# A change to a kernel

A Trainium2 kernel in raw Bass. Each change is traced through the code before it is run; then its result is given, and at the end why.

## The inputs

From the reference program:

~~~python
D_MODEL = 1024
BATCH = 1
SEQ = 2048
DEPTH = 2
DEC_BATCH = 8
DEC_SEQ = 1
PAST_LEN = 2048
PAGE_SIZE = 128
N_HEADS = 16
HEAD_DIM = 64
N_KV_HEADS = 4
Q_PER_KV = N_HEADS // N_KV_HEADS
IDX_HEADS = 8
IDX_DIM = 64
IDX_SCALE = (IDX_HEADS * IDX_DIM) ** -0.5
TOPK_MAX = 256
ROPE_THETA = 500000.0
ROPE_FRACTION = 4
Q_BLOCK = 128
ATTN_SIZES = (N_HEADS * HEAD_DIM, N_KV_HEADS * HEAD_DIM, N_KV_HEADS * HEAD_DIM,
              IDX_HEADS * IDX_DIM, IDX_DIM, IDX_HEADS)
ATTN_PROJ = sum(ATTN_SIZES)
ATTN_SPLITS = tuple(int(s) for s in np.cumsum(ATTN_SIZES)[:-1])
D_RNN = D_MODEL
RG_BLOCKS = 8
RG_BLOCK_W = D_RNN // RG_BLOCKS
CONV_W = 4
RG_C = 8.0
N_GROUPS = 4
EXPERTS_PER_GROUP = 8
N_EXPERTS = N_GROUPS * EXPERTS_PER_GROUP
TOPK_IN_GROUP = 2
D_EXPERT = 256
MOE_BLOCK = 128
N_ATTN = (DEPTH + 1) // 2
N_REC = DEPTH // 2
EPS = 1e-6
kernel_name = 'dsa_rglru_hier_moe_adaln_step'
~~~

The reference program's inputs, by name, type and shape:

~~~text
x_prompt: float32 [1, 2048, 1024]
x_sample: float32 [8, 1, 1024]
cache_k: float32 [1, 160, 128, 4, 64]
cache_v: float32 [1, 160, 128, 4, 64]
cache_kidx: float32 [1, 160, 128, 64]
state_h: float32 [1, 8, 1024]
state_conv: float32 [1, 8, 3, 1024]
page_table: int32 [8, 16]
c_prompt: float32 [1, 1024]
c_sample: float32 [8, 1024]
ada_w: float32 [2, 1024, 6144]
ada_b: float32 [2, 6144]
norm_mix_g: float32 [2, 1024]
norm_ffn_g: float32 [2, 1024]
norm_final_g: float32 [1024]
attn_w_in: float32 [1, 1024, 2120]
attn_w_out: float32 [1, 1024, 1024]
rec_w_in: float32 [1, 1024, 2048]
rec_conv_w: float32 [1, 4, 1024]
rec_conv_b: float32 [1, 1024]
rec_w_a: float32 [1, 8, 128, 128]
rec_b_a: float32 [1, 1024]
rec_w_x: float32 [1, 8, 128, 128]
rec_b_x: float32 [1, 1024]
rec_lambda: float32 [1, 1024]
rec_w_out: float32 [1, 1024, 1024]
moe_w_group: float32 [2, 1024, 4]
moe_b_group: float32 [2, 4]
moe_w_expert: float32 [2, 1024, 32]
moe_b_expert: float32 [2, 32]
moe_w1: float32 [2, 32, 1024, 512]
moe_w2: float32 [2, 32, 256, 1024]
~~~

## The kernel

This version passes the check below. Parts that the changes do not touch are left out, as marked.

~~~python
import math
from contextlib import ExitStack
import concourse.bass as bass
import numpy as np
from concourse import mybir
F32 = mybir.dt.float32
BF16 = mybir.dt.bfloat16
I32 = mybir.dt.int32
ALU = mybir.AluOpType
ACT = mybir.ActivationFunctionType
AX = mybir.AxisListType
P = 128
D = 1024
KC = D // P
SEQ = 2048
NT = SEQ // P
# ... lines 17 to 20 left out
H, DH, NKV = 16, 64, 4
GQ = H // NKV
IH, IDIM = 8, 64
IDX_SCALE = float((IH * IDIM) ** -0.5)
TOPK = 256
ROT = DH // 4
# ... lines 27 to 35 left out
NB = -(-(2 * NTOK) // BLK) + NE
NPAIR = -(-NB // 2)
MIN_BLOCKS = 2 * -(-(2 * NTOK) // (2 * BLK))
NBR = 2 * NPAIR + 2
# ... lines 40 to 45 stand in the diff
        self.whole_run, self.pool_dma = whole_run, pool_dma
    def __enter__(self):
        return self
    def __call__(self, name):
# ... lines 50 to 71 left out
def two_by_two(eng, body):
    with eng.Fori(0, NT // 2) as j:
        body(j * 2, 0, P)
        body(j * 2 + 1, 1, P)
    body(NT, 0, NS)
def with_next(eng, body):
    body(0, 0, P, P)
    body(1, 1, P, P)
    with eng.Fori(1, NT // 2 - 1) as j:
        body(j * 2, 0, P, P)
        body(j * 2 + 1, 1, P, P)
    body(NT - 2, 0, P, P)
    body(NT - 1, 1, P, NS)
    body(NT, 0, NS, 0)
def rows_of(prompt, sample, t, rows):
    return prompt[bass.ds(t * P, P)] if rows == P else sample[0:NS]
def phase_modulation(nc, T):
    with ExitStack() as ctx, Semaphores(nc, T["whole_run"]) as sems:
        def sb(name, shape, dt=F32):
            return ctx.enter_context(nc.sbuf_tensor("modulation_" + name, shape, dt))
# ... lines 92 to 99 left out
        pair = T["V1"][:, :, :, :].rearrange("p t n d -> p (t n d)").rearrange("p (u k c) -> p u k c", u=2, k=KC)
        slab = [pair[:, 0], pair[:, 1], T["KT"][:, :, :].rearrange("p n s -> p (n s)").rearrange("p (k c) -> p k c", k=KC), slab3[:, :, :]]
# ... lines 102 to 111 left out
        with nc.Block() as block:
# ... lines 113 to 125 left out
            def _(pool):
# ... lines 127 to 131 left out
                pool.affine_select(out=ident[:, :], in_=ident[:, :], compare_op=ALU.not_equal, fill=1.0,
# ... lines 133 to 187 left out
    for half in range(2):
# ... lines 189 to 191 left out
def phase_project(nc, T):
    with ExitStack() as ctx, Semaphores(nc, T["whole_run"], ("out_done0", "out_done1")) as sems:
        def sb(name, shape, dt=F32):
            return ctx.enter_context(nc.sbuf_tensor("project_" + name, shape, dt))
# ... lines 196 to 221 left out
        with nc.Block() as block:
            @block.sync
            def _(sp):
                load_modulation(sp, T, 0, 1, gain[:, 0], gain[:, 1], mod_in)
                load_modulation(sp, T, 0, 0, shift[:, 0], shift[:, 1], mod_in)
                sp.dma_start(rope[:, 0:NT], T["rope"][0:SEQ].rearrange("(t p) r -> p t r", p=P)).then_inc(mod_in, 16)
                sp.dma_start(rope[0:NS, NT], T["rope"][SEQ:SEQ + NS]).then_inc(mod_in, 16)
# ... lines 229 to 234 left out
            def _(pool):
                pool.memset(V1[:, :, :, DH:P], 1.0).then_inc(v_copied, 1)
# ... lines 237 to 242 left out
                def store(t, b, rows):
                    pool.wait_ge(roped, t + 1)
                    if rows == P:
                        pool.tensor_copy(V1[:, bass.ds(t, 1), :, 0:DH],
                                         proj[:, b:b + 1, C_V:C_QI].rearrange("p a (n d) -> p a n d", d=DH)).then_inc(v_copied, 1)
# ... lines 248 to 261 left out
                pool.wait_ge(v_copied, 1 + NT)
                for b in range(2):
                    pool.wait_ge(out_done[b], 16 * 6 * (NT // 2 + 1 - b))
            @block.scalar
            def _(act):
# ... lines 267 to 275 left out
                def keep_keys(t):
                    act.wait_ge(k_turned, 2 + t + 1)
                    act.activation(KT[:, :, bass.ds(t * P, P)], psK[:, 0:2, :], ACT.Copy).then_inc(kT_copied, 1)
                    for half in range(2):
                        act.activation(kiT[half * DH:(half + 1) * DH, bass.ds(t * P, P)], psK[0:DH, 2, :],
# ... lines 281 to 301 left out
            def _(dve):
# ... lines 303 to 315 left out
                def body(t, b, rows, ahead):
# ... lines 317 to 319 left out
                    for c0, nh, r0 in ((0, H + NKV, 0), (C_QI, IH + 1, H + NKV)):
                        head = proj[0:rows, b, c0:c0 + nh * DH].rearrange("p (h d) -> p h d", d=DH)
# ... lines 322 to 336 left out
            def _(pe):
# ... lines 338 to 348 left out
                def turn_keys(t, b):
# ... lines 350 to 353 left out
                    pe.transpose(psK[0:DH, 2, :], proj[:, b, C_KI:C_WI], ident[:, :]).then_inc(k_turned, 1)
# ... lines 355 to 369 left out
def cum(per, t):
    return sum(per[:t])
def phase_attend(nc, T):
    with ExitStack() as ctx, Semaphores(nc, T["whole_run"], ("y_out",)) as sems:
        def sb(name, shape, dt=F32):
            return ctx.enter_context(nc.sbuf_tensor("attend_" + name, shape, dt))
# ... lines 376 to 378 left out
        KTb = sb("KTb", [P, NKV // 2, SEQ], BF16)
        w_out = sb("w_out", [P, KC, D])
        gate = sb("gate", [P, D])
        identb4 = sb("identb4", [P, GQ, P], BF16)
        causal = sb("causal", [P, P])
        q_rows = sb("q_rows", [P, D])
# ... lines 385 to 391 stand in the diff
        count = sb("count", [P, 1])
        step = sb("step", [P, 1], I32)
        cand = sb("cand", [P, 1], I32)
        balance = sb("balance", [P, 1])
        other = sb("other", [P, 1], I32)
        passed = sb("passed", [P, SEQ], BF16)
        hide = sb("hide", [P, SEQ], BF16)
# ... lines 399 to 404 stand in the diff
        oT = sb("oT", [P, KC, P])
        total = sb("total", [P, KC, P])
        x = sb("x", [P, D])
        y = sb("y", [P, D])
        big = ctx.enter_context(nc.psum_tensor("attend_big", [P, 4, 512], F32))
        aux = ctx.enter_context(nc.psum_tensor("attend_aux", [P, 2, 512], F32))
        turned = aux[:, :, :].rearrange("p a (k q) -> p (a k) q", q=P)
        po = ctx.enter_context(nc.psum_tensor("attend_po", [P, 2, 512], F32))
        (const_in, q_in, qi_in, x_in, q_turned, qT_ready, qTb_ready, qi_turned, qiT_ready, unit_filled, maxed, negmax_done,
         diag_done, dotted, relud, summed, scaled, hidden, st_filled, exped, pv_done, o_copied, o_normed,
         projected, y_copied, y_done, y_out, consts, spare) = (sem(n) for n in (
             "const_in", "q_in", "qi_in", "x_in", "q_turned", "qT_ready", "qTb_ready", "qi_turned", "qiT_ready", "unit_filled",
             "maxed", "negmax_done", "diag_done", "dotted", "relud", "summed", "scaled", "hidden", "st_filled",
# ... lines 418 to 424 stand in the diff
        I = [IH * c for c in CUTS]
        S = [NKV * (t + 1) for t in TILE]
        PIECES = 37
        def steps():
            return range(-3, NT + 1)
        def there(m):
            return 0 <= m < NT
        def slots(i):
            return S[i] // 2 if there(i) else 1
        def share_of(n, s, first, last):
            if not first <= s < last:
                return range(0)
            s, of = s - first, last - first
# ... lines 438 to 445 stand in the diff
                return range(0)
            weight = [1] if n == 1 else [2 if k < middle(i) else 1 for k in range(n - 1)] + [0]
            if n > 8:
                weight[n - 2] = 0
            done, of = sum(weight[:s]), sum(weight)
            return range(PIECES * done // of, PIECES * (done + weight[s]) // of)
        def normal_at(i, s):
            if middle(i) <= 2:
                return range(5) if s == min(1, middle(i)) else range(0)
            return share_of(5, s, 1, middle(i))
        def pairs_at(i, s):
            return share_of(I[i + 3] // 2, s, middle(i), slots(i)) if there(i + 3) else range(0)
        def piece(m, k):
            j, rest = divmod(k, 2 * CUTS[m])
            c, half = divmod(rest, 2)
            h = 2 * j + half
            earlier = k - 1 if half else k - 2 * CUTS[m] + 1
            return h, slice(512 * c, min(512 * c + 512, L[m])), earlier
        def all_chosen(m):
            return L[m] <= TOPK
        def by_act(m):
            return L[m] >= 1024
        def asked_of(m):
            return 31 * sum(by_act(k) for k in range(m))
        def rows_of_half(half):
            return slice(half * DH, half * DH + DH)
        threshold = cand[:, 0:1].bitcast(F32)
        def rows_at(m):
            return slice(TILE[m] * P, TILE[m] * P + P)
        with nc.Block() as block:
            @block.sync
            def _(sp):
# ... lines 478 to 484 left out
                for i in steps():
                    if there(i + 3) and i + 3 > 0:
# ... lines 487 to 489 left out
                    if there(i + 2) and i + 2 > 0:
# ... lines 491 to 493 left out
                    if there(i - 1):
# ... lines 495 to 497 left out
            def _(pool):
                pool.memset(causal[:, :], 0.0).then_inc(consts, 1)
                pool.wait_ge(consts, 1)
                pool.affine_select(out=causal[:, :], in_=causal[:, :], compare_op=ALU.is_ge, fill=MASKED,
                                   base=0, pattern=[[-1, P]], channel_multiplier=1).then_inc(consts, 1)
                for n in range(GQ):
# ... lines 504 to 520 stand in the diff
                        pool.wait_ge(st_filled, sum(S[:m - 1]))
                    for half in range(2):
                        pool.drain()
                        pool.tensor_copy(half_hide[rows_of_half(half), m % 2, half, 0:L[m]], hide[rows_of_half(half), 0:L[m]]).then_inc(split_done, 1)
                def spread_maxima(m):
                    pool.wait_ge(crossed, 2 * (m + 1))
                    for half in range(2):
                        r = rows_of_half(1 - half)
                        pool.drain()
                        pool.tensor_tensor(half_bias[r, m % 2, half, :, :], identb4[r, 0:1, (1 - half) * DH:(2 - half) * DH].broadcast_to([DH, H, DH]),
                                           othermax[r, :].rearrange("p (h a) -> p h a", a=1).broadcast_to([DH, H, DH]), ALU.mult).then_inc(diag_done, 1)
                def residual(m):
# ... lines 533 to 537 left out
                    pool.wait_ge(x_in, 16 * (m + 1))
                    pool.tensor_tensor(y[:, :], y[:, :], x[:, :], ALU.add).then_inc(y_done, 1)
                    pool.wait_ge(y_done, m + 1)
                    pool.sem_inc(spare, 1)
# ... lines 542 to 551 stand in the diff
                        spread_maxima(i + 1)
                    if there(i - 1):
                        residual(i - 1)
                    if there(i + 2):
                        narrow(i + 2)
                pool.wait_ge(y_out, 16 * NT)
# ... lines 558 to 564 stand in the diff
                        act.wait_ge(st_filled, g + 1)
                        act.wait_ge(pv_done, g + 1)
                        act.activation(PT[:, g % 4, :], big[:, g % 4, :], ACT.Exp).then_inc(exped, 1)
                def copy_out(i, j):
                    for n in range(2):
                        act.wait_ge(pv_done, 4 + sum(S[:i]) + (j + 1) * S[i] // 2 - (1 - n))
                        heads = po[:, n, :].rearrange("p (h q) -> p h q", q=P)
                        at = (2 * j + n) * GQ // 2
                        for half in range(2):
                            for dst, a in ((oT, 0), (total, DH)):
                                act.activation(dst[half * DH:(half + 1) * DH, at:at + GQ // 2, :],
                                               heads[a:a + DH, half:GQ:2, :], ACT.Copy).then_inc(o_copied, 1)
                def take_projection(i):
                    for half in range(2):
# ... lines 579 to 581 left out
                        act.activation(y[:, half * 512:half * 512 + 512], aux[:, half, :], ACT.Copy).then_inc(y_copied, 1)
                def take_index_queries(m):
                    act.wait_ge(qi_turned, m + 1)
                    act.activation(qiT[:, :, :], aux[:, 0, :].rearrange("p (k q) -> p k q", q=P), ACT.Copy).then_inc(qiT_ready, 1)
                def rectify(m, pair):
                    for k in (2 * pair, 2 * pair + 1):
                        n = sum(I[:m]) + k
                        h, keys, earlier = piece(m, k)
                        act.wait_ge(dotted, n + 1)
                        act.wait_ge(summed, n + 1)
                        act.activation(relu[:, k % 4, 0:keys.stop - keys.start], aux[:, k % 2, 0:keys.stop - keys.start], ACT.Relu).then_inc(relud, 1)
                def weigh(m, r):
                    act.wait_ge(asked, asked_of(m) + r + 1)
                    act.activation(passed[:, 0:L[m]], score[:, m % 2, 0:L[m]], ACT.Sign, bias=threshold,
                                   accum_out=balance[:, :]).then_inc(balanced, 1)
                def take_queries(m):
                    act.wait_ge(q_turned, m + 1)
                    for half in range(2):
                        for r in range(2):
                            src = turned[half * DH:(half + 1) * DH].rearrange("p (j r c) q -> p r j c q", r=2, c=2)
                            dst = qT[r * DH:(r + 1) * DH, m % 3].rearrange("p (j c f) q -> p f j c q", c=2, f=2)
                            act.activation(dst[:, half], src[:, r], ACT.Copy, scale=DH ** -0.5).then_inc(qT_ready, 1)
                for i in steps():
                    for s in range(slots(i)):
                        if there(i):
                            exponentials(i, s)
                        if s == 0 and there(i - 1):
                            copy_out(i - 1, 1)
                        if s == middle(i):
                            if there(i - 1):
                                take_projection(i - 1)
                            if there(i):
                                copy_out(i, 0)
                            if there(i + 3):
                                take_index_queries(i + 3)
                        for pair in pairs_at(i, s):
                            rectify(i + 3, pair)
                        if there(i + 2) and by_act(i + 2):
                            for r in pieces_at(i, s):
                                if r < 31:
                                    weigh(i + 2, r)
                    if there(i + 2):
                        take_queries(i + 2)
            @block.vector
# ... lines 626 to 637 stand in the diff
                        dve.drain()
                        if m:
                            dve.wait_ge(diag_done, 2 * m)
                        for half in range(2):
                            dve.tensor_copy(othermax[rows_of_half(1 - half), :], negmax[rows_of_half(half), :]).then_inc(crossed, 1)
                def normalise(i, part):
                    dve.wait_ge(o_copied, 16 * (i + 1))
                    if part < 4:
                        dve.reciprocal(total[:, 2 * part:2 * part + 2, :], total[:, 2 * part:2 * part + 2, :])
                    else:
                        dve.drain()
                        dve.tensor_tensor(oT[:, :, :], oT[:, :, :], total[:, :, :], ALU.mult).then_inc(o_normed, 1)
                def scale_weights(m):
                    dve.wait_ge(qi_in, 16 * (m + 1))
                    dve.tensor_scalar(wi[:, :], qi_rows[:, 512:520], IDX_SCALE, None, ALU.mult).then_inc(scaled, 1)
                    dve.drain()
                def add_up(m, pair):
                    n0 = sum(I[:m])
                    for k in (2 * pair, 2 * pair + 1):
                        h, keys, earlier = piece(m, k)
                        dst, part = score[:, m % 2, keys], relu[:, k % 4, 0:keys.stop - keys.start]
                        dve.wait_ge(relud, n0 + k + 1)
                        if h == 0:
                            dve.tensor_scalar(dst, part, wi[:, 0:1], None, ALU.mult).then_inc(summed, 1)
                        else:
                            dve.wait_ge(summed, 4 + n0 + earlier + 1)
                            dve.scalar_tensor_tensor(dst, part, wi[:, h:h + 1], dst, ALU.mult, ALU.add).then_inc(summed, 1)
                    if 2 * pair + 2 == I[m]:
                        dve.drain()
                        dve.tensor_tensor(score[:, m % 2, L[m] - P:L[m]], score[:, m % 2, L[m] - P:L[m]], causal[:, :], ALU.add)
                def counted(m, bound, op):
                    dve.drain()
                    dve.tensor_scalar(passed[:, 0:L[m]], score[:, m % 2, 0:L[m]], bound, 0.0, op, ALU.add, accum_out=count[:, :])
                    dve.drain()
                def search_with_act(m, r):
# ... lines 673 to 677 left out
                    elif r < 32:
                        bit = 31 - r
                        dve.wait_ge(balanced, asked_of(m) + r)
                        dve.tensor_scalar(step[:, :], balance[:, :], 2 * TOPK - 1.0 - L[m], float(1 << bit), ALU.is_lt, ALU.mult)
# ... lines 682 to 706 left out
                def search(m, r):
                    if r > 32:
                        finish_search(m, r - 33)
                    elif all_chosen(m):
                        return
                    elif by_act(m):
                        search_with_act(m, r)
                    elif r == 32:
                        return
                    elif r == 0:
                        counted(m, 0.0, ALU.is_ge)
                        dve.tensor_scalar(step[:, :], count[:, :], TOPK - 0.5, -1.0, ALU.is_lt, ALU.mult)
                        dve.drain()
                        dve.tensor_scalar(cand[:, :], step[:, :], 1 << 30, None, ALU.bitwise_xor)
                    else:
                        bit = 31 - r
                        counted(m, threshold, ALU.is_ge)
                        dve.tensor_scalar(step[:, :], count[:, :], TOPK - 0.5, float(1 << bit), ALU.is_lt, ALU.mult)
                        dve.drain()
                        dve.scalar_tensor_tensor(cand[:, :], step[:, :], (1 << bit) >> 1, cand[:, :],
                                                 ALU.bitwise_xor, ALU.bitwise_xor)
                def finish_search(m, part):
                    w = L[m]
                    out, at = hide[:, 0:w], score[:, m % 2, 0:w]
                    if all_chosen(m):
# ... lines 732 to 745 stand in the diff
                    elif part == 1:
                        dve.drain()
                        dve.tensor_tensor_scan(passed[:, 0:w], out, out, count[:, 0:1], ALU.add, ALU.bypass)
                    elif part == 2:
                        dve.drain()
                        dve.scalar_tensor_tensor(out, passed[:, 0:w], 0.0, out, ALU.is_gt, ALU.mult)
                    else:
                        dve.drain()
# ... lines 754 to 777 stand in the diff
                def biased(i, k):
                    n, b = place_of(i, k)
                    g = sum(S[:i]) + k
                    pe.wait_ge(exped, g + 1)
                    bank = big[:, g % 4, :].rearrange("p (a q) -> p a q", a=GQ)
                    keys = slice(b * P, (b + 1) * P)
                    for half in range(2):
                        pe.matmul(bank[:, :, half * DH:half * DH + DH], half_hide[:, i % 2, half, keys],
                                  half_bias[:, i % 2, half, n * GQ:(n + 1) * GQ, :].rearrange("p a q -> p (a q)"), start=(half == 0), stop=False)
                def scored_by_keys(i, k):
                    n, b = place_of(i, k)
                    g = sum(S[:i]) + k
                    r = slice(n % 2 * DH, n % 2 * DH + DH)
                    pe.matmul(big[:, g % 4, :], KT[r, n // 2, b * P:(b + 1) * P],
                              qT[r, i % 3, n // 2 * GQ:(n // 2 + 1) * GQ, :].rearrange("p a q -> p (a q)"),
                              start=False, stop=True).then_inc(st_filled, 1)
                def with_values(i, k):
                    n, b = place_of(i, k)
                    g = sum(S[:i]) + k
                    pe.wait_ge(exped, 4 + g + 1)
# ... lines 798 to 813 stand in the diff
                        pe.wait_ge(y_copied, 2 * i)
                    else:
                        pe.wait_ge(const_in, 16 * (KC + 2))
                    pe.wait_ge(o_normed, i + 1)
                    for half in range(2):
                        for k in range(KC):
                            last = pe.matmul(aux[:, half, :], oT[:, k, :], w_out[:, k, half * 512:half * 512 + 512],
                                             start=(k == 0), stop=(k == KC - 1))
                        last.then_inc(projected, 1)
                def aux_is_read(i):
                    pe.wait_ge(maxed, 2 + sum(U[:max(i + 2, 0)]))
                    if i > 0:
                        pe.wait_ge(y_copied, 2 * i)
                def turn_index_queries(m):
                    pe.wait_ge(qi_in, 16 * (m + 1))
                    aux_is_read(m - 3)
                    if m:
                        pe.wait_ge(relud, sum(I[:m]))
                    for k in range(IH // 2):
                        last = pe.transpose(aux[:, 0, k * P:(k + 1) * P], qi_rows[:, k * P:(k + 1) * P], ident[:, :])
                    last.then_inc(qi_turned, 1)
                def index(m, pair):
                    n0 = sum(I[:m])
                    for k in (2 * pair, 2 * pair + 1):
                        h, keys, earlier = piece(m, k)
                        r = slice(h % 2 * DH, h % 2 * DH + DH)
# ... lines 840 to 843 left out
                        pe.matmul(aux[:, k % 2, 0:keys.stop - keys.start], qiT[r, h // 2, :], kiT[r, keys], start=True, stop=True).then_inc(dotted, 1)
                def turn_queries(m):
                    pe.wait_ge(q_in, 16 * (m + 1))
                    aux_is_read(m - 2)
                    pe.wait_ge(relud, sum(I[:m + 2]))
# ... lines 849 to 851 left out
                for i in steps():
                    for s in range(slots(i)):
                        if there(i):
                            if s == 0:
                                pe.wait_ge(diag_done, 2 * (i + 1))
                                pe.wait_ge(split_done, 2 * (i + 1))
                            for k in (2 * s, 2 * s + 1):
# ... lines 859 to 865 stand in the diff
                        for pair in pairs[:early]:
                            index(i + 3, pair)
                        if s:
                            with_values(i, 2 * s - 2)
                            with_values(i, 2 * s - 1)
                        elif there(i - 1):
                            with_values(i - 1, S[i - 1] - 2)
                            with_values(i - 1, S[i - 1] - 1)
                        for u in units[len(units) // 2:]:
                            fill(i + 1, u)
                        if s == middle(i):
                            if there(i - 1):
                                project(i - 1)
                            if there(i + 3):
                                turn_index_queries(i + 3)
                        for pair in pairs[early:]:
                            index(i + 3, pair)
                    if there(i + 2):
                        turn_queries(i + 2)
def phase_sample_index(nc, T):
    with ExitStack() as ctx, Semaphores(nc, T["whole_run"], ("kis_in0", "kis_in1", "kis_in2", "kis_in3")) as sems:
        def sb(name, shape, dt=F32):
            return ctx.enter_context(nc.sbuf_tensor("index_" + name, shape, dt))
        def sem(name):
            return sems("index_" + name)
        PARTS, PAIRS, SLABS = 4, 4, 6
        GROUPS = PAGE // (2 * PAIRS)
        TP = PAGE // PARTS
# ... lines 894 to 898 left out
        parts = sb("parts", [P, PARTS], I32)
# ... lines 900 to 915 left out
        hide = sb("hide", [P, W])
# ... lines 917 to 953 left out
        keys = T["cache_kidx"].rearrange("a t d -> (a t d)").rearrange("(r x) -> r x", x=TP * IDIM)
        threshold = cand[:, 0:1].bitcast(F32)
        value_at = values[:, :].rearrange("p (b x) -> p b x", x=NPAGE * 2 * NS + 2)[:, :, 0:NPAGE * 2 * NS].rearrange("p b (j y) -> p b j y", y=2 * NS)
        with nc.Block() as block:
# ... lines 958 to 974 left out
            def _(pool):
                pool.wait_ge(parts_ready, PARTS)
                for c in range(PARTS):
                    pool.sem_inc(spare, 1)
                    pool.indirect_dma_start(out=kis[:, c * TP:(c + 1) * TP, :].rearrange("p t d -> p (t d)"), out_offset=None,
                                            in_=keys,
                                            in_offset=bass.IndirectOffsetOnAxis(ap=parts[:, c:c + 1], axis=0)).then_inc(kis_in[c], 16)
# ... lines 982 to 985 left out
                pool.affine_select(out=blk[:, :], in_=blk[:, :], compare_op=ALU.is_ge, fill=0.0,
                                   base=0, pattern=[[-NPAGE, NS]], channel_multiplier=1).then_inc(consts, 1)
                pool.affine_select(out=last_page[:, :], in_=last_page[:, :], compare_op=ALU.is_ge, fill=0.0,
                                   base=1 - NPAGE, pattern=[[-NPAGE, NS]], channel_multiplier=1).then_inc(consts, 1)
                pool.wait_ge(consts, 4)
                pool.affine_select(out=blk[:, :], in_=blk[:, :], compare_op=ALU.is_ge, fill=0.0,
                                   base=NPAGE - 1, pattern=[[NPAGE, NS]], channel_multiplier=-1).then_inc(consts, 1)
                pool.affine_select(out=last_page[:, :], in_=last_page[:, :], compare_op=ALU.is_ge, fill=0.0,
# ... lines 994 to 1031 left out
            def _(dve):
                dve.memset(cond[:, :, :], 0.0)
                dve.tensor_reduce(same_row[:, :], ident[:, :].rearrange("p (g r) -> p r g", r=32)[:, 0:R, :], AX.X, ALU.add).then_inc(cond_ready, 1)
# ... lines 1035 to 1037 left out
                for c in range(PARTS):
                    dve.tensor_scalar(parts[:, c:c + 1], pages[:, :], float(PARTS), float(c), ALU.mult, ALU.add).then_inc(parts_ready, 1)
# ... lines 1040 to 1049 left out
                for half in range(2):
                    dve.tensor_copy(qi2[half * DH:(half + 1) * DH, half, :], ps_misc[0:IDIM, 0:NS * IH]).then_inc(q_ready, 1)
# ... lines 1052 to 1106 left out
                dve.tensor_reduce(count[:, :], taken[:, 0:PAGE], AX.X, ALU.add).then_inc(counted_, 1)
# ... lines 1108 to 1127 left out
                pairs = listed_T[:, :, :].rearrange("p a (b y) -> p b a y", y=2)
                dve.scalar_tensor_tensor(T["pick_idx"][:, :, :], pairs[:, :, :, 1], float(PAGE), pairs[:, :, :, 0], ALU.mult, ALU.add)
            @block.tensor
            def _(pe):
# ... lines 1132 to 1190 left out
                part = modulation()
# ... lines 1192 to 1216 left out
def phase_sample_attend(nc, T):
    with ExitStack() as ctx, Semaphores(nc, T["whole_run"], ("k_in0", "k_in1", "k_in2", "k_in3", "v_in")) as sems:
        def sb(name, shape, dt=F32):
            return ctx.enter_context(nc.sbuf_tensor("sample_" + name, shape, dt))
# ... lines 1221 to 1234 left out
        hide = sb("hide", [P, W])
# ... lines 1236 to 1265 left out
        with nc.Block() as block:
            @block.sync
            def _(sp):
                for b in range(NS):
                    sp.dma_start(q_rows[b * H:(b + 1) * H, :],
                                 T["qs"][SEQ + b:SEQ + b + 1, 0:D].rearrange("a (h d) -> (a h) d", d=DH)).then_inc(q_in, 16)
# ... lines 1272 to 1282 left out
            def _(pool):
# ... lines 1284 to 1291 left out
                pool.affine_select(out=head_in[:, :, :], in_=head_in[:, :, :], compare_op=ALU.is_ge, fill=0.0,
                                   base=0, pattern=[[-H, NS], [-GQ, NKV]], channel_multiplier=1).then_inc(head_done, 1)
                pool.wait_ge(head_done, 2)
                pool.affine_select(out=head_in[:, :, :], in_=head_in[:, :, :], compare_op=ALU.is_ge, fill=0.0,
                                   base=GQ - 1, pattern=[[H, NS], [GQ, NKV]], channel_multiplier=-1).then_inc(head_done, 1)
            @block.scalar
            def _(act):
                act.wait_ge(q_turned, 3)
                for pair in range(2):
                    act.activation(KT[:, :, pair, TOPK], ps_pT[:, 3 * P + pair * NS:3 * P + (pair + 1) * NS], ACT.Copy).then_inc(kT_ready, 1)
# ... lines 1302 to 1304 left out
                act.wait_ge(maxed, 1)
# ... lines 1306 to 1308 left out
                for half in range(HALVES):
                    act.activation(own_columns(PT[:, half]), ps_pT[:, half * P:(half + 1) * P].rearrange("p (b h) -> p b h", h=H), ACT.Copy).then_inc(pT_ready, 1)
            @block.vector
            def _(dve):
                dve.memset(qm[:, :, :], 0.0).then_inc(zeroed, 1)
                dve.memset(PT[:, :, :], 0.0).then_inc(zeroed, 1)
                dve.memset(hide[:, :], 0.0).then_inc(zeroed, 1)
# ... lines 1316 to 1330 left out
                dve.tensor_reduce(negmax[:, :], s[:, :], AX.X, ALU.max, negate=True).then_inc(maxed, 1)
# ... lines 1332 to 1340 left out
                dve.tensor_reduce(o[:, :], o_all[:, :, :].rearrange("p n d -> p d n"), AX.X, ALU.add).then_inc(o_ready, 1)
                dve.wait_ge(o_turned, 1)
                for half in range(2):
                    dve.tensor_copy(oT[half * DH:(half + 1) * DH, :, :],
                                    ps_q[0:DH, 2 * P:3 * P].rearrange("p (b k a) -> p a k b", k=KC, a=2)[:, half]).then_inc(oT_ready, 1)
# ... lines 1346 to 1351 left out
            def _(pe):
                pe.wait_ge(q_in, 16 * NS)
                pe.transpose(ps_q[0:DH, 0:NS * H], q_rows[:, :], ident[:, :]).then_inc(q_turned, 1)
                pe.wait_ge(own_in, 32)
                for pair in range(2):
                    pe.transpose(ps_pT[:, 3 * P + pair * NS:3 * P + (pair + 1) * NS], k_own[:, pair * P:(pair + 1) * P], ident[0:NS, 0:NS]).then_inc(q_turned, 1)
# ... lines 1358 to 1393 left out
                pe.transpose(ps_q[0:DH, 2 * P:3 * P], o[:, :], ident[:, :]).then_inc(o_turned, 1)
# ... lines 1395 to 1401 left out
def phase_route(nc, T, l, src):
    with ExitStack() as ctx, Semaphores(nc, T["whole_run"]) as sems:
        def sb(name, shape, dt=F32):
            return ctx.enter_context(nc.sbuf_tensor(f"route{l}_" + name, shape, dt))
# ... lines 1406 to 1430 left out
        before = sb("before", [P, P], BF16)
# ... lines 1432 to 1466 left out
        with nc.Block() as block:
# ... lines 1468 to 1519 left out
            def _(act):
# ... lines 1521 to 1539 left out
                act.wait_ge(h_out[0], 16 * (NT // 2 + 1))
                act.wait_ge(h_out[1], 16 * (NT // 2))
            @block.vector
            def _(dve):
# ... lines 1544 to 1571 left out
                def wide(v, n):
# ... lines 1573 to 1586 left out
                dve.tensor_tensor(tmp[:, :, 0:NG], glog, wide(best[:, 0, :], NG), ALU.subtract).then_inc(vec, 1)
# ... lines 1588 to 1615 left out
                dve.tensor_tensor(chosen[:, :, :], tmp[:, :, :], wide(valid[:, :], NE), ALU.mult).then_inc(chosen_done, 1)
# ... lines 1617 to 1716 left out
def phase_experts(nc, T, l):
    with ExitStack() as ctx, Semaphores(nc, T["whole_run"], ("x_in0", "x_in1")) as sems:
        def sb(name, shape, dt=F32):
            return ctx.enter_context(nc.sbuf_tensor(f"experts{l}_" + name, shape, dt))
# ... lines 1721 to 1878 left out
def phase_combine(nc, T, l, src, dst, final):
    DEEP = 4
    with ExitStack() as ctx, Semaphores(nc, T["whole_run"], tuple(f"y_in{b}" for b in range(DEEP))) as sems:
        def sb(name, shape, dt=F32):
            return ctx.enter_context(nc.sbuf_tensor(f"combine{l}_" + name, shape, dt))
# ... lines 1884 to 1891 left out
        junk = sb("junk", [P, D])
# ... lines 1893 to 1904 left out
        with nc.Block() as block:
# ... lines 1906 to 1950 left out
            def _(act):
                def weigh(t, b, rows):
                    act.wait_ge(y_in[b], 32 * turn(t))
                    act.activation(y[0:rows, b, 0, :], y[0:rows, b, 0, :], ACT.Copy, scale=share[0:rows, t:t + 1, 0]).then_inc(weighed, 1)
# ... lines 1955 to 1988 left out
def phase_recurrent(nc, T, src, dst):
    with ExitStack() as ctx, Semaphores(nc, T["whole_run"]) as sems:
        def sb(name, shape, dt=F32):
            return ctx.enter_context(nc.sbuf_tensor("recurrent_" + name, shape, dt))
# ... lines 1993 to 2053 left out
        with nc.Block() as block:
            @block.sync
            def _(sy):
                def modulation(chunk, tile_, row, rows, s):
                    for half in range(2):
                        part = T["mods"][1, chunk * 2 + half, row:row + rows, :]
                        sy.dma_start(tile_[0:(P if rows == 1 else rows), half * 512:half * 512 + 512],
                                     part.broadcast_to([P, 512]) if rows == 1 else part).then_inc(s, 16)
# ... lines 2062 to 2167 left out
            def _(dve):
# ... lines 2169 to 2221 left out
                def body(q, W, rows, ahead):
                    def weigh(c):
                        n = q * KC + c
                        dve.wait_ge(a_done, 2 + n + 1)
                        dve.scalar_tensor_tensor(thi[:, c % 2, 0:W], thi[:, c % 2, 0:W], 1.0, xc[:, c % 2, 0:W], ALU.add, ALU.mult)
                        dve.drain()
                        dve.scalar_tensor_tensor(v[:, c, 0:W], a[:, c, 0:W], 1.0, thi[:, c % 2, 0:W], ALU.add, ALU.mult).then_inc(v_done, 1)
# ... lines 2229 to 2455 left out
~~~

## The check

Each version is built for the chip and then run in the instruction-level simulator with its race detector on. The run must end, and the outputs must be finite and agree with the reference within bounds. A version can fail by a data race, a semaphore race, a deadlock, NaN or inf, wrong values, a read of memory that it has not written, or a refusal by the build. The simulator fills memory that was never written with NaN and refuses most reads of bytes that still belong to an earlier tile.

## Change 1, to the kernel above

~~~diff
--- before.py
+++ after.py
@@ -40,6 +40,7 @@
 PLAN_START, PLAN_LAST, PLAN_END = NB, NB + NE, NB + NE + 1
 MASKED = -1.0e30
 BIG = 1.0e30
+LOWEST = -3.0e38
 class Semaphores:
     def __init__(self, nc, whole_run, pool_dma=()):
         self.nc, self.ctx, self.all = nc, ExitStack(), []
@@ -385,7 +386,7 @@
         qi_rows = sb("qi_rows", [P, 520])
         wi = sb("wi", [P, IH])
         qT = sb("qT", [P, 3, H // 2, P])
-        qTb = sb("qTb", [P, H, P], BF16)
+        qTb = sb("qTb", [P, H // 2, P], BF16)
         qiT = sb("qiT", [P, IH // 2, P])
         score = sb("score", [P, 2, SEQ])
         relu = sb("relu", [P, 4, 512])
@@ -399,6 +400,7 @@
         half_hide = sb("half_hide", [P, 2, 2, SEQ], BF16)
         half_bias = sb("half_bias", [P, 2, 2, H, DH], BF16)
         othermax = sb("othermax", [P, H])
+        junk = sb("junk", [P, 2, 512], BF16)
         mx = sb("mx", [P, H, 4])
         negmax = sb("negmax", [P, H])
         PT = sb("PT", [P, 4, 512])
@@ -418,7 +420,8 @@
              "exped", "pv_done", "o_copied", "o_normed", "projected", "y_copied", "y_done",
              "y_out", "consts", "spare"))
         crossed, split_done, asked, balanced = (sem(n) for n in ("crossed", "split_done", "asked", "balanced"))
-        TILE = [0] + list(range(1, NT, 2)) + list(range(NT - 2, 0, -2))
+        RAMP = [1, 4, 8, 12]
+        TILE = RAMP + [t for t in range(NT - 1, -1, -1) if t not in RAMP]
         L = [P * (t + 1) for t in TILE]
         CUTS = [-(-l // 512) for l in L]
         U = [H * c for c in CUTS]
@@ -438,8 +441,11 @@
             return range(n * s // of, n * (s + 1) // of)
         def middle(i):
             return slots(i) // 2
-        def units_at(i, s):
-            return share_of(U[i + 1], s, 0, max(middle(i), 1)) if there(i + 1) else range(0)
+        def unit_pairs_at(i, s):
+            return share_of(U[i + 1] // 2, s, 0, max(middle(i), 1)) if there(i + 1) else range(0)
+        def unit_pair(m, v):
+            jg, c = divmod(v, CUTS[m])
+            return jg // GQ, jg % GQ, c, slice(512 * c, min(512 * c + 512, L[m]))
         def pieces_at(i, s):
             n = slots(i)
             if not there(i + 2):
@@ -504,17 +510,16 @@
                     pool.tensor_copy(identb4[:, n, :], ident[:, :]).then_inc(consts, 1)
                 for n in range(NKV // 2):
                     pool.tensor_copy(KTb[:, n, :], KT[:, n, :]).then_inc(consts, 1)
-                pool.memset(qTb[:, :, :], 0.0).then_inc(consts, 1)
                 for half in range(2):
                     pool.drain()
                     pool.memset(half_hide[rows_of_half(1 - half), :, half, :], 1.0).then_inc(consts, 1)
-                pool.wait_ge(consts, 7 + GQ)
+                pool.wait_ge(consts, 6 + GQ)
                 for half in range(2):
                     for b in range(2):
                         pool.drain()
                         pool.tensor_copy(half_bias[rows_of_half(half), b, half, :, :],
                                          identb4[rows_of_half(half), 0:1, half * DH:half * DH + DH].broadcast_to([DH, H, DH])).then_inc(consts, 1)
-                pool.wait_ge(consts, 11 + GQ)
+                pool.wait_ge(consts, 10 + GQ)
                 def split_hide(m):
                     pool.wait_ge(hidden, m + 1)
                     if m > 1:
@@ -542,10 +547,7 @@
                     pool.dma_start(T["xa"][rows_at(m), :], y[:, :]).then_inc(y_out, 16)
                 def narrow(m):
                     pool.wait_ge(qT_ready, 4 * (m + 1))
-                    for r in range(2):
-                        pool.drain()
-                        pool.tensor_copy(qTb[r * DH:(r + 1) * DH, :, :].rearrange("p (j r g) q -> p r j (g q)", r=2, g=GQ)[:, r],
-                                         qT[r * DH:(r + 1) * DH, m % 3].rearrange("p (j g) q -> p j (g q)", g=GQ)).then_inc(qTb_ready, 1)
+                    pool.tensor_copy(qTb[:, :, :], qT[:, m % 3]).then_inc(qTb_ready, 1)
                 for i in steps():
                     if there(i + 1):
                         split_hide(i + 1)
@@ -558,7 +560,7 @@
             @block.scalar
             def _(act):
                 act.sem_inc(exped, 4)
-                act.wait_ge(consts, 11 + GQ)
+                act.wait_ge(consts, 10 + GQ)
                 def exponentials(i, s):
                     for k in (2 * s, 2 * s + 1):
                         g = sum(S[:i]) + k
@@ -626,12 +628,17 @@
             def _(dve):
                 dve.sem_inc(maxed, 2)
                 dve.sem_inc(summed, 4)
-                dve.wait_ge(consts, 11 + GQ)
+                dve.wait_ge(consts, 10 + GQ)
                 def largest(m, u):
-                    h, c = divmod(u, CUTS[m])
-                    wide = min(512, L[m] - 512 * c)
+                    j, g, c, keys = unit_pair(m, u // 2)
+                    h = (2 * j + u % 2) * GQ + g
+                    wide = keys.stop - keys.start
+                    if u == 0:
+                        dve.wait_ge(hidden, m + 1)
                     dve.wait_ge(unit_filled, sum(U[:m]) + u + 1)
-                    dve.tensor_reduce(mx[:, h, c:c + 1], aux[:, u % 2, 0:wide], AX.X, ALU.max).then_inc(maxed, 1)
+                    dve.wait_ge(maxed, sum(U[:m]) + u + 1)
+                    dve.tensor_tensor_reduce(junk[:, u % 2, 0:wide], aux[:, u % 2, 0:wide], hide[:, keys], 1.0, LOWEST,
+                                             ALU.add, ALU.max, mx[:, h, c:c + 1]).then_inc(maxed, 1)
                     if u == U[m] - 1:
                         dve.drain()
                         dve.tensor_reduce(negmax[:, :], mx[:, :, 0:CUTS[m]], AX.X, ALU.max, negate=True).then_inc(negmax_done, 1)
@@ -732,14 +739,13 @@
                         if part == 3:
                             if m:
                                 dve.wait_ge(split_done, 2 * m)
-                                dve.wait_ge(unit_filled, sum(U[:m]))
+                            dve.drain()
                             dve.memset(out, 0.0)
                             dve.drain()
                             dve.tensor_tensor(hide[:, w - P:w], hide[:, w - P:w], causal[:, :], ALU.add).then_inc(hidden, 1)
                     elif part == 0:
                         if m:
                             dve.wait_ge(split_done, 2 * m)
-                            dve.wait_ge(unit_filled, sum(U[:m]))
                         counted(m, threshold, ALU.is_gt)
                         dve.tensor_scalar(out, at, threshold, None, ALU.is_equal)
                         dve.tensor_scalar(count[:, :], count[:, :], -float(TOPK), None, ALU.add)
@@ -754,24 +760,34 @@
                         dve.scalar_tensor_tensor(out, at, threshold, out, ALU.is_lt, ALU.add)
                         dve.drain()
                         dve.tensor_scalar(out, out, -BIG, None, ALU.mult).then_inc(hidden, 1)
+                def rounds_at(i, s, n, of):
+                    rounds = pieces_at(i, s)
+                    rounds = range(rounds.start, max(min(rounds.stop, 33), rounds.start))
+                    return rounds[len(rounds) * n // of:len(rounds) * (n + 1) // of]
                 for i in steps():
                     for s in range(slots(i)):
-                        for u in units_at(i, s):
-                            largest(i + 1, u)
-                        if there(i - 1):
-                            for part in normal_at(i, s):
-                                normalise(i - 1, part)
-                        if s == middle(i) and there(i + 3):
-                            scale_weights(i + 3)
-                        for pair in pairs_at(i, s):
-                            add_up(i + 3, pair)
-                        if there(i + 2):
-                            for r in pieces_at(i, s):
+                        units, pairs = unit_pairs_at(i, s), pairs_at(i, s)
+                        parts = max(len(units), len(pairs), 1)
+                        for n in range(parts):
+                            for r in rounds_at(i, s, n, parts):
+                                search(i + 2, r)
+                            if n < len(units):
+                                largest(i + 1, 2 * units[n])
+                                largest(i + 1, 2 * units[n] + 1)
+                            if n == 0 and there(i - 1):
+                                for part in normal_at(i, s):
+                                    normalise(i - 1, part)
+                            if n == 0 and s == middle(i) and there(i + 3):
+                                scale_weights(i + 3)
+                            if n < len(pairs):
+                                add_up(i + 3, pairs[n])
+                        for r in pieces_at(i, s):
+                            if r > 32:
                                 search(i + 2, r)
             @block.tensor
             def _(pe):
                 pe.sem_inc(pv_done, 4)
-                pe.wait_ge(consts, 11 + GQ)
+                pe.wait_ge(consts, 10 + GQ)
                 def place_of(i, k):
                     j, rest = divmod(k, S[i] // 2)
                     return 2 * j + rest % 2, rest // 2
@@ -798,16 +814,15 @@
                     if b == 0 and i + n // 2 > 0:
                         pe.wait_ge(o_copied, 8 * (2 * i + n // 2))
                     pe.matmul(po[:, n % 2, :], V1[:, b, n, :], PT[:, g % 4, :], start=(b == 0), stop=(b == S[i] // NKV - 1)).then_inc(pv_done, 1)
-                def fill(m, u):
-                    h, c = divmod(u, CUTS[m])
-                    n = min(512, L[m] - 512 * c)
-                    keys = slice(512 * c, 512 * c + n)
-                    if u == 0:
-                        pe.wait_ge(qTb_ready, 2 * (m + 1))
-                        pe.wait_ge(hidden, m + 1)
-                    pe.wait_ge(maxed, sum(U[:m]) + u + 1)
-                    pe.matmul(aux[:, u % 2, 0:n], identb4[:, 0, :], hide[:, keys], start=True, stop=False)
-                    pe.matmul(aux[:, u % 2, 0:n], qTb[:, h, :], KTb[:, h // GQ // 2, keys], start=False, stop=True).then_inc(unit_filled, 1)
+                def fill(m, v):
+                    j, g, c, keys = unit_pair(m, v)
+                    if v == 0:
+                        pe.wait_ge(qTb_ready, m + 1)
+                    for half in range(2):
+                        r = rows_of_half(half)
+                        pe.wait_ge(maxed, sum(U[:m]) + 2 * v + half + 1)
+                        pe.matmul(aux[:, half, 0:keys.stop - keys.start], qTb[r, j * GQ + g, :], KTb[r, j, keys],
+                                  start=True, stop=True).then_inc(unit_filled, 1)
                 def project(i):
                     pe.wait_ge(maxed, 2 + sum(U[:i + 3]))
                     if i:
@@ -859,7 +874,7 @@
                                 biased(i, k)
                             for k in (2 * s, 2 * s + 1):
                                 scored_by_keys(i, k)
-                        units, pairs = units_at(i, s), pairs_at(i, s)
+                        units, pairs = unit_pairs_at(i, s), pairs_at(i, s)
                         early = 0 if s == middle(i) else (len(pairs) + 1) // 2
                         for u in units[:len(units) // 2]:
                             fill(i + 1, u)
~~~

### Trace

1. The diff, hunk by hunk.
- `LOWEST` is a new constant.
- `qTb` shrinks from H to H // 2 rows of 128 bf16 (4096 to 2048 bytes per partition).
- `junk` is new: [P, 2, 512] bf16, 2048 bytes, so the space is unchanged.
- `TILE` gets a new order.
- `units_at` becomes `unit_pairs_at` with a decoder `unit_pair`.
- Pool drops one memset, its `consts` counts drop by one, and `narrow` becomes one copy with one `qTb_ready` increment.
- `largest` adds `hide` on the Vector engine by `tensor_tensor_reduce`.
- `finish_search` loses two `unit_filled` waits and gains a drain.
- The Vector main loop interleaves search rounds, maxima and `add_up`.
- `fill` issues two 64-row matmuls per pair, into aux banks 0 and 1. The PE loop uses the pair ranges.

2. `TILE` = [1,4,8,12,15,14,13,11,10,9,7,6,5,3,2,0], each of 16 tiles once. So L[0..3] = 256, 640, 1152, 1664, CUTS = 1, 2, 3, 4 and S[0] = 8. `all_chosen` holds for m = 0 and m = 15. `by_act` is false for 0 and 1, true for 2 and 3. Nothing is lost or repeated.

3. Do the `consts` counts add up? Causal gives 2, identb4 gives 4, KTb 2, half_hide 2: 10 = 6 + GQ with GQ = 4. Four half_bias copies make 14 = 10 + GQ. The waits of act, dve and pe name the same total.

4. Does the compact `qTb` hold the right head? Old code put head j*8 + r*4 + g from qT row j*4 + g on half r. New `fill` reads `qTb[r, j * GQ + g, :]` with `KTb[r, j, keys]`, and `largest` stores at h = (2j + u%2)*GQ + g. These are the same heads. `pool.tensor_copy(qTb[:, :, :], qT[:, m % 3])` may overwrite while PE reads? Pool runs `spread_maxima(i + 1)` first, whose wait on `crossed` follows the last `largest(i + 1)`, which followed every `unit_filled`. That ordering covers it.

5. Bank reuse in `fill`: unit u = 2v + half waits for `maxed` at sum + u + 1, and two were given at the start, so unit u − 2 has been read from that bank. The two matmuls use different row groups but different banks, which is what the Trainium skill's PSUM page asks of row tiles.

6. `largest` has one PSUM input and one SBUF input, both from partition 0; the skill's limit of one PSUM tensor input is kept. `junk[:, u % 2]` reuse is ordered by `dve.wait_ge(maxed, sum(U[:m]) + u + 1)`. `hide` is complete because `dve.wait_ge(hidden, m + 1)` stands at u = 0.

7. Removed `unit_filled` waits: PE no longer reads `hide`, only Vector and Pool do. Pool is covered by `split_done`. Can `finish_search(i + 2)` overwrite `hide` before `largest(i + 1)` has read it? Finish rounds run after the slot's units, and at i = 0 in slot 2, while units end in slot 1. `counted` drains first, and the all-chosen branch has the added drain. This holds.

8. Now the Vector loop against the unchanged Activation loop. Activation in one slot does all `rectify(i + 3, pair)` and only afterwards `weigh(i + 2, r)`. Vector used to do every `add_up` of the slot before any search round; now rounds come between `add_up` calls. Can a round wait for a `weigh` that sits behind a `rectify` needing a later `add_up`?

9. Take i = 0: slots = 4, middle = 2. Weights are [2, 2, 1] + [0], sum 5, so `pieces_at` gives 0–13, 14–28, 29–36 and none. m = 2 has L = 1152, so Activation takes part, and `asked_of(2)` = 0. For m = 3, I = 8*4 = 32, sixteen pairs, shared over slots 2 and 3: slot 2 has pairs 0–7. Units of m = 1 end in slot 1, so in slot 2 `parts` = 8.

10. `rounds_at(0, 2, n, 8)` cuts rounds 29, 30, 31, 32: 4n//8 to 4(n+1)//8 gives round 29 at n = 1, 30 at n = 3, 31 at n = 5, 32 at n = 7. Round 29 waits for `balanced` ≥ 29, met by `weigh(2, 28)` of slot 1. Round 30 at n = 3 executes `dve.wait_ge(balanced, asked_of(m) + r)`, so needs 30, that is `weigh(2, 29)`. That call belongs to slot 2 on Activation, behind all eight rectify pairs.

11. How far can Activation go? Before n = 3 Vector has done `add_up` of pairs 0, 1, 2, k = 0–5, so `summed` stands at 4 + n0 + 6 = n0 + 10. `rectify` waits for `summed` ≥ n0 + k + 1. k = 9 needs n0 + 10 and passes; k = 10, in pair 5, needs n0 + 11, which only `add_up` of pair 3 gives. That stands after round 30 on Vector. Vector waits for Activation and Activation for Vector. `weigh` is the only printed incrementer of `balanced`, and Activation runs in program order, so nothing else can break it.

12. Is slot 2 reached at all? In slots 0 and 1 there are no pairs, so `weigh` follows only exponentials. Those wait for `st_filled`, which PE issues ahead of that slot's fills, and for `pv_done`: slot 0 and 1 need at most 4, already given. In slot 2 Activation needs `pv_done` from with_values in PE slots 1 and 2, then `qi_turned`; PE needs `maxed` of m = 1, finished in slot 1. The negative steps have one slot each, and their searches are m = 0 (all chosen) and m = 1 (not `by_act`), so no `balanced` wait occurs. The cycle is met first here. Lines 840–843 and 673–677 are left out; the cycle rests on the printed waits alone.

13. Weighing: steps 3 to 7 show no race, no bad operand and no unwritten read in the new accesses. The cycle of steps 9 to 11 is the same on every schedule, since it follows from the program order of two queues and fixed counts. The forecast is that the run stops in the attend phase, tile step 0, slot 2, with Vector on `balanced` and Activation on `summed`.

Verdict before the run: it deadlocks (chance of passing: 4 in 100).

### Result

The version deadlocked.

~~~text
DeadlockException: Deadlock detected!
simulate(): machine quiescent with 31 timeline(s) still parked — deadlock:
  core 0 I-11544: parked on SemWait { wait: SyncWait { sync_type: semaphore, id: 144, ant_name: Some("attend_maxed"), wait_mode: sem_ge_imm, wait_value: Some(5), wait_reg: None }, receive_overhead_ns: 29 }
  core 0 I-1595: parked on SemWait { wait: SyncWait { sync_type: semaphore, id: 141, ant_name: Some("attend_qi_turned"), wait_mode: sem_ge_imm, wait_value: Some(3), wait_reg: None }, receive_overhead_ns: 0 }
  core 0 I-1741: parked on SemWait { wait: SyncWait { sync_type: semaphore, id: 163, ant_name: Some("attend_crossed"), wait_mode: sem_ge_imm, wait_value: Some(2), wait_reg: None }, receive_overhead_ns: 8 }
  core 0 I-2155: parked on SemWait { wait: SyncWait { sync_type: semaphore, id: 141, ant_name: Some("attend_qi_turned"), wait_mode: sem_ge_imm, wait_value: Some(3), wait_reg: None }, receive_overhead_ns: 8 }
  core 0 I-2157: p
~~~

## Trying a fix

The printed part of the message, which is cut, shows `attend_maxed` parked at 5 and `attend_qi_turned` at 3. At i = -1, with one slot, PE places all eight pairs of `fill(0, v)` before `turn_index_queries(2)`. Vector does units 0 and 1, so `maxed` is 4; `fill(0, 2)` needs 5. The new loop then calls `add_up(2, 0)`, whose `relud` needs `rectify`, behind Activation's wait for `qi_turned` 3. The setting-off line is `if n < len(pairs):`. A repair must finish units before pairs; this overlap exists only there. The cycle of steps 9 to 11 is a second fault, so Activation needs Vector's partition of rounds. Sharing `rounds_at` keeps the interleaving, which moving every round behind `add_up` would undo.

~~~diff
--- before.py
+++ after.py
@@ -456,4 +456,8 @@
             done, of = sum(weight[:s]), sum(weight)
             return range(PIECES * done // of, PIECES * (done + weight[s]) // of)
+        def rounds_at(i, s, n, of):
+            rounds = pieces_at(i, s)
+            rounds = range(rounds.start, max(min(rounds.stop, 33), rounds.start))
+            return rounds[len(rounds) * n // of:len(rounds) * (n + 1) // of]
         def normal_at(i, s):
             if middle(i) <= 2:
@@ -617,10 +621,12 @@
                             if there(i + 3):
                                 take_index_queries(i + 3)
-                        for pair in pairs_at(i, s):
-                            rectify(i + 3, pair)
-                        if there(i + 2) and by_act(i + 2):
-                            for r in pieces_at(i, s):
-                                if r < 31:
+                        units, pairs = unit_pairs_at(i, s), pairs_at(i, s)
+                        parts = max(len(units) + len(pairs), 1)
+                        for n in range(parts):
+                            for r in rounds_at(i, s, n, parts):
+                                if r < 31 and by_act(i + 2):
                                     weigh(i + 2, r)
+                            if pairs and n >= len(units):
+                                rectify(i + 3, pairs[n - len(units)])
                     if there(i + 2):
                         take_queries(i + 2)
@@ -761,12 +767,8 @@
                         dve.drain()
                         dve.tensor_scalar(out, out, -BIG, None, ALU.mult).then_inc(hidden, 1)
-                def rounds_at(i, s, n, of):
-                    rounds = pieces_at(i, s)
-                    rounds = range(rounds.start, max(min(rounds.stop, 33), rounds.start))
-                    return rounds[len(rounds) * n // of:len(rounds) * (n + 1) // of]
                 for i in steps():
                     for s in range(slots(i)):
                         units, pairs = unit_pairs_at(i, s), pairs_at(i, s)
-                        parts = max(len(units), len(pairs), 1)
+                        parts = max(len(units) + len(pairs), 1)
                         for n in range(parts):
                             for r in rounds_at(i, s, n, parts):
@@ -780,6 +782,6 @@
                             if n == 0 and s == middle(i) and there(i + 3):
                                 scale_weights(i + 3)
-                            if n < len(pairs):
-                                add_up(i + 3, pairs[n])
+                            if pairs and n >= len(units):
+                                add_up(i + 3, pairs[n - len(units)])
                         for r in pieces_at(i, s):
                             if r > 32:
~~~

At i = -1 all units now precede the first `add_up`. Elsewhere `rectify` and `weigh` follow Vector's order, and `rectify` needs only sums two pairs back. The main new risk is slot 0, where `copy_out(i - 1, 1)` stands behind PE's first fills: at i = 1 two pairs are filled, needing only pair 0's maxima, before which only round 0 stands. Counts and space are unchanged. Left-out waits and the new values remain uncertain. Chance of passing: 80 in 100.

The patched version passed the check.

The pass confirms the joint patch in the simulator; the patched version was not run on a chip. It cures the order, and gives up only Vector's interleaving of `largest` with `add_up` in step -1. No run tested the Activation hunk alone; steps 9 to 11 call for it. The risk in slot 0 that the forecast names is not new with the patch: from i = 1 on, slot 0 has no pairs, so the patch leaves the order there as change 1 made it.

## Why change 1 failed

The rule is that in-order queues that wait on one another, here three of them, need one merged order in which each increment stands before the wait that counts it. It comes from the code: an increment never arrives if it stands in its queue behind a wait that can only be met after that increment. The first kernel kept such an order, with every `largest` of a slot before any `add_up`, and `add_up` and `rectify` before the rounds and `weigh`. A chip running the failing program would hang too (not run).

The trace in hindsight. The forecast outcome was right, but another cycle, met earlier, produced it. Step 8 looked at the right loop but followed only search rounds against `add_up`, not `largest` against `add_up`.

Step 12 is false: "The cycle is met first here." Step -1 stops first, because pairs and units share its only slot; checking only `balanced` waits missed `relud`.

Step 13 is false where it forecasts "tile step 0, slot 2, with Vector on `balanced` and Activation on `summed`". The true place is step -1, slot 0, with Vector on `relud` by the code, Activation on `qi_turned` and PE on `maxed`.

Steps 9 to 11 recount correctly as a second cycle on the printed lines, which no run reached. The patched version lacks it: Activation issues `weigh` per n through the same `rounds_at`. Its pass is in line with steps 3 to 7, whose accesses it keeps.

To carry over. When loops on one engine are interleaved, walk the warm-up steps too, where work from several stages falls into one slot, and compare the new order with the unchanged order of every engine it waits on.
